# A change to a kernel

A Trainium2 kernel in raw Bass. Each change is traced through the code before it is run; then its result is given, and at the end why.

## The inputs

From the reference program:

~~~python
D_MODEL = 1024
BATCH = 1
SEQ = 256
DEPTH = 1
ATTN_HEADS = 8
ATTN_HEAD_DIM = 64
ATTN_WIDTH = ATTN_HEADS * ATTN_HEAD_DIM
MOBA_BLOCK = 256
MOBA_TOP_K = 3
Q_BLOCK = 128
MLSTM_HEADS = 4
MLSTM_HEAD_DIM = 128
MLSTM_WIDTH = MLSTM_HEADS * MLSTM_HEAD_DIM
MLSTM_CHUNK = 128
CONV_WIDTH = 4
FFN_HIDDEN = -(-8 * D_MODEL // (3 * 256)) * 256
NORM_EPS = 1e-6
IN_SPLITS = (ATTN_WIDTH, ATTN_WIDTH, ATTN_WIDTH,
             MLSTM_WIDTH, MLSTM_WIDTH, MLSTM_WIDTH, MLSTM_WIDTH,
             MLSTM_HEADS, MLSTM_HEADS, D_MODEL, D_MODEL)
IN_WIDTH = sum(IN_SPLITS)
kernel_name = 'hybrid_moba_mlstm_swiglu'
_drawn_inputs = setup_inputs
def setup_inputs(seed: int = 0) -> dict:
    key = jax.random.key(seed)
    ks = jax.random.split(key, 16)
    f32 = jnp.float32
    nrm = lambda k, shp: jax.random.normal(k, shp, f32)
    return {
        'x': nrm(ks[0], (BATCH, SEQ, D_MODEL)),
        'mix_norm_g': 1.0 + 0.02 * nrm(ks[1], (DEPTH, D_MODEL)),
        'w_in': nrm(ks[2], (DEPTH, D_MODEL, IN_WIDTH)) * D_MODEL ** -0.5,
        'conv_qk': nrm(ks[3], (DEPTH, CONV_WIDTH, 2 * MLSTM_WIDTH)) * CONV_WIDTH ** -0.5,
        'b_igate': 0.1 * nrm(ks[4], (DEPTH, MLSTM_HEADS)),
        'b_fgate': jnp.linspace(3.0, 6.0, MLSTM_HEADS, dtype=f32)[None, :] + 0.1 * nrm(ks[5], (DEPTH, MLSTM_HEADS)),
        'mlstm_norm_g': 1.0 + 0.02 * nrm(ks[6], (DEPTH, MLSTM_WIDTH)),
        'w_out_attn': nrm(ks[7], (DEPTH, ATTN_WIDTH, D_MODEL)) * ATTN_WIDTH ** -0.5,
        'w_out_mlstm': nrm(ks[8], (DEPTH, MLSTM_WIDTH, D_MODEL)) * MLSTM_WIDTH ** -0.5,
        'w_o': nrm(ks[9], (DEPTH, D_MODEL, D_MODEL)) * D_MODEL ** -0.5,
        'ffn_norm_g': 1.0 + 0.02 * nrm(ks[10], (DEPTH, D_MODEL)),
        'w_ffn_gate': nrm(ks[11], (DEPTH, D_MODEL, FFN_HIDDEN)) * D_MODEL ** -0.5,
        'w_ffn_up': nrm(ks[12], (DEPTH, D_MODEL, FFN_HIDDEN)) * D_MODEL ** -0.5,
        'w_ffn_down': nrm(ks[13], (DEPTH, FFN_HIDDEN, D_MODEL)) * FFN_HIDDEN ** -0.5,
        'final_norm_g': 1.0 + 0.02 * nrm(ks[14], (D_MODEL,)),
    }
def setup_inputs(seed=0):
    import zlib
    import numpy as np
    out = dict(_drawn_inputs(seed))
    spreads = {}
    factors = {'mix_norm_g': 2.738,
     'b_igate': 64.0,
     'mlstm_norm_g': 5.43,
     'ffn_norm_g': 4.402,
     'final_norm_g': 8.265}
    for name, (base, spread) in spreads.items():
        noise = np.random.default_rng([zlib.crc32(name.encode()), seed]).standard_normal(out[name].shape)
        drawn = base * np.exp(spread * noise) if base else spread * noise
        out[name] = jnp.asarray(drawn.astype(out[name].dtype))
    for name, factor in factors.items():
        out[name] = (out[name] * factor).astype(out[name].dtype)
    return out
~~~

## The kernel

This version passes the check below. Parts that the changes do not touch are left out, as marked.

~~~python
from contextlib import ExitStack
import concourse.bass as bass
from concourse import mybir
ALU = mybir.AluOpType
ACT = mybir.ActivationFunctionType
F32 = mybir.dt.float32
F32R = mybir.dt.float32r
BF16 = mybir.dt.bfloat16
P = 128
S = 256
T = S // P
D = 1024
KT = D // P
H_A, D_A = 8, 64
H_M, D_M = 4, 128
W_A, W_M = H_A * D_A, H_M * D_M
CONV = 4
F = 2816
EPS = 1e-6
MASKED = -1e30
LOWEST = -3.0e38
Q_A, K_A, V_A = 0, W_A, 2 * W_A
Q_M = 3 * W_A
K_M, V_M, O_M = Q_M + W_M, Q_M + 2 * W_M, Q_M + 3 * W_M
I_M = Q_M + 4 * W_M
G_A = I_M + 2 * H_M
G_M = G_A + D
CH = 2048
RAW = 3
RING = 6
BLOCKS = [Q_M, K_M, Q_A, K_A, V_A, V_M, O_M, G_A, G_A + 512, G_M, G_M + 512]
FEATURE_MAJOR = 4
GATES = 7
NB = len(BLOCKS)
C_OUT = 2 * NB
C_WO = C_OUT + 4
C_FFN = C_WO + 4
SETS = 3
PLAIN = 5
SUMS = ("T1", "T2", "T3", "T4")
QUARTERS = tuple(slice(D // 4 * n, D // 4 * (n + 1)) for n in range(4))
HALVES = (slice(0, D // 2), slice(D // 2, D))
WARM = 23
AHEAD = 4
def slot_of(c):
    return c % RING
def places():
    names = [("NG", 0), ("NU", 0), ("NG", 1), ("NU", 1), ("dN", 0), ("NG", 2), ("NU", 2)]
    for p in range(SETS):
        if p == 0:
            names += [("T1", p), ("B11", p), ("B22", p), ("dN", 1), ("T2", p), ("B21", p), ("T3", p)]
        else:
            names += [("T1", p), ("B11", p), ("B22", p), ("dA", p - 1), ("T2", p), ("dB", p - 1), ("T3", p), ("B21", p)]
        if p + 1 < SETS:
            names += [("dN", p + 2), ("T4", p), ("NG", p + 3), ("NU", p + 3)]
        else:
            names += [("T4", p), ("dN", p + 2), ("dA", p), ("dB", p)]
    return {name: C_FFN + n for n, name in enumerate(names)}
AT = places()
C_SETS = C_FFN + 4
def lo_place(name, p):
    return 2 * AT[name, p]
def sum_place(name, p):
    return 2 * AT[name, p] - 3
def sum_count(name, p):
    return 2 * p + (1 if name == "T1" else 2)
def grown_count(name, p):
    return 32 * p + (16 if name == "T2" else 32)
SUM_AHEAD = {AT[n, p] - 1: (n, p) for n, p in AT if n in ("T1", "T3")}
FORM = {c: form for form, c in AT.items()}
def landings():
    last = [max(c for c in range(C_SETS) if c % RAW == r) for r in range(RAW)]
    free = [(2 * c, "lo", c + 1) for c in last] + [(2 * C_FFN + 3, "normed", 4)]
    value = [c // RAW + 1 for c in last] + [0]
    where = {}
    def place(name, p, *uses):
        buf = min(range(RAW + 1), key=lambda n: free[n][0])
        value[buf] += 1
        where[name, p] = (buf, 16 * value[buf], *free[buf][1:])
        free[buf] = max((sum_place(n, p), "sum", sum_count(n, p)) if n in SUMS and made else
                        (lo_place(n, p), "lo", AT[n, p] + 1) for n, made in uses)
    for c in range(C_SETS, C_FFN + len(AT)):
        name, p = FORM[c]
        if name == "T1":
            place("B11", p, ("T1", True), ("B11", False))
            place("B12", p, ("T3", True))
            place("B22", p, ("T3", False))
        elif name not in SUMS + ("B11", "B22"):
            place(name, p, (name, False))
    return where
LANDED = landings()
def split_behind(c):
    name, p = FORM[c]
    if (name, p) == ("dN", 0):
        return [c + RING - 1, c + RING]
    if name != "NU":
        return [c + RING] if c + RING in FORM else []
    first = AT["T1", 0]
    if p == 0:
        return [c + RING - 1]
    if p == 1:
        return [first, first + 1]
    return [n for n in (c + RING - 1, c + RING) if n in FORM]
def set_column(p):
    return 768 + 768 * p
def plain_column(n):
    return 256 * n if n < 3 else 1280 + 768 * (n - 3)
def build(nc, x, mix_norm_g, w_in, conv_qk, b_igate, b_fgate, mlstm_norm_g, w_out_attn,
          w_out_mlstm, w_o, ffn_norm_g, w_ffn_gate, w_ffn_up, w_ffn_down, final_norm_g, out):
    x_d = x[0].rearrange("(t p) n -> p t n", p=P)
# ... lines 111 to 118 left out
    with ExitStack() as ctx:
        def sb(name, shape, dt=F32):
            return ctx.enter_context(nc.sbuf_tensor(name, shape, dt))
        def sem(name):
            return ctx.enter_context(nc.semaphore(name))
# ... lines 124 to 128 left out
        yT_hi = sb("yT_hi", [P, 8, S], F32R)
        yT_lo = sb("yT_lo", [P, 8, S], F32R)
        x_sb = sb("x_sb", [P, T * D])
        region_a = sb("region_a", [P, T * D])
        region_b = sb("region_b", [P, T * D])
        v_ml = sb("v_ml", [P, T * H_M * (D_M + 1)])
        at_v_att = nc.sbuf_base
        v_att = sb("v_att", [P, T * W_A])
        o_sb = sb("o_sb", [P, T * W_M])
# ... lines 138 to 143 left out
        hS = nc.alloc_sbuf_tensor_at("hS", [P, 2, 4, 512], F32R, offset=at_w_ml)
        assert nc.sbuf_base - at_w_ml == 2 * 4 * 512 * 4 and at_w_ml - at_v_att == CH * 4
        hid_n = sb("hid_n", [P, 512])
        ident = sb("ident", [P, P])
        gcol = sb("gcol", [P, KT])
        vcol = sb("vcol", [P, 36])
        sumsq = sb("sumsq", [P, 12])
# ... lines 151 to 171 left out
        gate0, up0, gate1, up1 = (region_a[:, 512 * n:512 * (n + 1)] for n in range(4))
# ... lines 173 to 193 left out
        pp = ctx.enter_context(nc.psum_tensor("pp", [P, 4, 512], F32))
        pa = ctx.enter_context(nc.psum_tensor("pa", [P, 4, 512], F32))
        xT = [pa[:, k % 4, k // 4 * S:(k // 4 + 1) * S] for k in range(KT)]
        def score_bank(p, e):
            return pa[:, 2 * (1 - p % 2) + e, :]
        def pT_of(p):
            if p % 2 == 0:
                return pT
            return (region_a, region_b)[p // 2][:, 0:768].rearrange("p (e n) -> p e n", e=2)
        def sums_of(h):
            n = D_M + 1
            if h == H_M - 1:
                return pa[:, 0:2, 2 * n:3 * n]
            return pa[:, (3, 0, 1)[h], 0:2 * n].rearrange("p (t n) -> p t n", t=T)
        va_first = pa[:, :, 384:512]
        def raw_of(buf):
            return w_raw3[:, :] if buf == RAW else w_raw[:, buf, :]
        def form_raw(name, p):
            if name in ("T1", "T2", "T4"):
                return region_b[:, :]
            return raw_of(LANDED["B22" if name == "T3" else name, p][0])
        def plain_banks(n):
            return (pp if n == 1 else pa)[:, 2:4, :]
        def plain_columns(n, name):
            first = slot_of(AT["NG", n]) < slot_of(AT["NU", n])
            return slice(0, 256) if first == (name == "NG") else slice(256, 512)
        def plain_yT(n):
            return 4 + 2 * (n % 2)
        def conv_in(ft):
            return pp[:, ft, 0:S] if ft < 4 else k_in[:, ft - 4, :]
        x_loaded = [sem(f"x_loaded{t}") for t in range(T)]
        gain_loaded = sem("gain_loaded")
# ... lines 226 to 237 left out
        chunk_loaded = [sem(f"chunk_loaded{s}") for s in range(RAW + 1)]
        hi_ready = sem("hi_ready")
        lo_ready = sem("lo_ready")
# ... lines 241 to 327 left out
        w_summed = sem("w_summed")
        w_grown = sem("w_grown")
        part_kept = sem("part_kept")
        part_added = sem("part_added")
        set_silu = sem("set_silu")
        set_prod = sem("set_prod")
        set_turned = sem("set_turned")
        set_hi_set = sem("set_hi_set")
        set_lo_set = sem("set_lo_set")
# ... lines 337 to 361 left out
        def ffn_source(name, p):
            if name in ("B11", "B12", "B21", "B22"):
                half = slice(0, 4) if name in ("B11", "B12") else slice(4, 8)
                return (gate_k if name in ("B11", "B21") else up_k)[:, half, set_column(p):set_column(p) + 512]
            if name in ("NG", "NU"):
                return (gate_k if name == "NG" else up_k)[:, :, plain_column(p):plain_column(p) + 256]
            row = plain_column(p) if name == "dN" else set_column(p) + (256 if name == "dB" else 0)
            return down_k[:, row // P:row // P + 2, :]
        def as_source(ap, src):
            return ap.rearrange("p (k n) -> p k n", n=src.shape[-1])
# ... lines 372 to 410 left out
        def _(pool):
            steps = [0]
            def link(ins):
                steps[0] += 1
                ins.then_inc(pool_step, 1)
                pool.wait_ge(pool_step, steps[0])
# ... lines 417 to 466 left out
            rsqrt(2)
            pool.wait_ge(x2_meansq_set, 1)
            nc.gpsimd.tensor_tensor(rstd[:, 3:4], meansq[:, 3:4], minus_half[:, 0:1], ALU.pow).then_inc(rstd_done, 1)
            def out_rsqrt(t):
                pool.wait_ge(x3_meansq_set[t], 1)
                nc.gpsimd.tensor_tensor(rstd[:, 4 + t:5 + t], meansq[:, 4 + t:5 + t], minus_half[:, 0:1],
                                        ALU.pow).then_inc(rstd_done, 1)
            def grow(name, p, src):
                behind = "T1" if name == "T2" else "T2"
                pool.wait_ge(lo_ready, AT[behind, p] + 1)
                if name == "T4":
                    pool.wait_ge(w_grown, grown_count("T2", p))
                nc.gpsimd.dma_start(as_source(region_b[:, :], src), src, accum_op=ALU.add).then_inc(w_grown, 16)
            for p in range(SETS):
                grow("T2", p, ffn_source("B22", p))
                grow("T4", p, ffn_source("B21", p))
            pool.wait_ge(gain_fin_loaded, 16)
            out_rsqrt(0)
            pool.wait_ge(x3_done[2], 1)
            nc.gpsimd.tensor_tensor(rb_t[:, 1, QUARTERS[0]], x_t[:, 1, QUARTERS[0]], gain_fin[:, QUARTERS[0]], ALU.mult
                                    ).then_inc(gained[2], 1)
            out_rsqrt(1)
        @block.scalar
        def _(act):
            def split_hi(c):
                act.wait_ge(chunk_loaded[c % RAW], 16 * (c // RAW + 1))
                if c >= RING:
                    act.wait_ge(chunk_used, c - RING + 1)
                nc.scalar.activation(w_hi[:, slot_of(c), :], w_raw[:, c % RAW, :], ACT.Copy).then_inc(hi_ready, 1)
            def square(n, h, wait, value):
                act.wait_ge(wait, value)
                if n > 2 or h:
                    act.wait_ge(sumsq_done, 2 * n + h - 4)
                half = slice(512 * h, 512 * (h + 1))
                nc.scalar.activation(o_sb[:, half], x_t[:, n % 2, half], ACT.Square, scale=D ** -0.5,
                                     accum_out=sumsq[:, 2 * n + h:2 * n + h + 1]).then_inc(sumsq_done, 1)
            def turn_hi(e, t, banks):
                for b in range(2):
                    act.wait_ge(turned, 2 * e + b + 1)
                    nc.scalar.activation(hT_hi[:, 4 * b:4 * b + 4, t * P:(t + 1) * P],
                                         banks[b].rearrange("p (k n) -> p k n", k=4), ACT.Copy).then_inc(hT_hi_set, 1)
# ... lines 508 to 518 left out
            def copy_k_in(h):
                act.wait_ge(chunk_used, 3 + h)
                nc.scalar.activation(k_in[:, 2 * h:2 * h + 2, :], pa[:, 2 * h:2 * h + 2, S:2 * S], ACT.Copy
                                     ).then_inc(k_in_rest, 1)
            def copy_rest(c):
                b, h = divmod(c, 2)
                act.wait_ge(chunk_used, c + 1)
                ft = 4 * (b - 2) + 2 * h
                nc.scalar.activation(qk_a[:, ft:ft + 2, :], pp[:, 2 * h:2 * h + 2, S:2 * S], ACT.Copy
                                     ).then_inc(qk_rest, 1)
# ... lines 529 to 535 left out
            def read_gate(b):
                n = b - GATES
                read_block(b, lambda t: (ra_t, rb_t)[n // 2][:, t, 512 * (n % 2):512 * (n % 2 + 1)], ACT.Sigmoid)
# ... lines 539 to 558 left out
            def ya_hi_second():
                act.wait_ge(pv_done, 4)
                nc.scalar.activation(yT_hi[:, 2:4, :], pa[:, 2, :].rearrange("p (f n) -> p f n", f=2), ACT.Copy
                                     ).then_inc(ya_hi_set, 2)
            def norm_half1(t):
                act.wait_ge(rstd_done, t + 1)
                nc.scalar.activation(rb_t[:, t, HALVES[1]], x_t[:, t, HALVES[1]], ACT.Copy, scale=rstd[:, t:t + 1]
                                     ).then_inc(half1_normed, 1)
            def xT_hi(k):
                act.wait_ge(turned, k + 1)
                nc.scalar.activation(hT_hi[:, k, :], xT[k], ACT.Copy, scale=gcol[:, k:k + 1]).then_inc(hT_hi_set, 1)
# ... lines 570 to 695 left out
            turn_hi(7, 1, (pp[:, 0, :], pp[:, 1, :]))
            def form_hi(c):
                name, p = FORM[c]
                if name in ("T1", "T3"):
                    act.wait_ge(w_summed, sum_count(name, p))
                elif name in SUMS:
                    act.wait_ge(w_grown, grown_count(name, p))
                else:
                    act.wait_ge(chunk_loaded[LANDED[name, p][0]], LANDED[name, p][1])
                act.wait_ge(chunk_used, c - RING + 1)
                nc.scalar.activation(w_hi[:, slot_of(c), :], form_raw(name, p), ACT.Copy).then_inc(hi_ready, 1)
            def plain_gate(n):
                act.wait_ge(chunk_used, AT["NU", n] + 1)
                nc.scalar.activation(hid_n[:, :].rearrange("p (t n) -> p t n", t=T),
                                     plain_banks(n)[:, :, plain_columns(n, "NG")], ACT.Silu).then_inc(plain_silu, 1)
            def plain_hi(n):
                act.wait_ge(plain_turned, n + 1)
                f = plain_yT(n)
                nc.scalar.activation(yT_hi[:, f:f + 2, :], pa[:, 3, :].rearrange("p (f n) -> p f n", f=2), ACT.Copy
                                     ).then_inc(plain_hi_set, 1)
            def keep(part, bank, name, p):
                act.wait_ge(chunk_used, AT[name, p] + 1)
                nc.scalar.activation(part, pa[:, bank, :], ACT.Copy).then_inc(part_kept, 1)
            nc.scalar.activation(sum4, pa[:, 0, :], ACT.Copy)
            act.wait_ge(hT_lo_set, 16)
            nc.scalar.activation(sum2, pp[:, 1, :], ACT.Copy).then_inc(h_copied, 1)
            form_hi(C_SETS)
            form_hi(C_SETS + 1)
            for c in range(C_FFN + 1, C_FFN + len(AT)):
# ... lines 725 to 727 left out
                if name == "NU":
                    if p == 1:
                        plain_hi(0)
                    elif p > 2:
                        act.wait_ge(set_turned, p - 2)
                        nc.scalar.activation(yT_hi[:, 0:4, :],
                                             pa[:, 0:2, :].rearrange("p b (f n) -> p (b f) n", f=2), ACT.Copy
                                             ).then_inc(set_hi_set, 1)
                    plain_gate(p)
                    if p == 0:
                        act.wait_ge(h_summed, 4)
                        nc.scalar.activation(hS[:, 0, :, :].rearrange("p f n -> p (f n)"), region_a[:, :], ACT.Copy
                                             ).then_inc(hS_hi_set, 1)
                elif name == "T1":
                    if p == 0:
                        act.wait_ge(hS_lo_set, 1)
                    keep(up1, 1, name, p)
                elif name == "B11":
                    keep(gate0, 0, name, p)
                elif name == "B22":
                    plain_hi(p + 2)
                elif name == "T2":
                    keep(up0, 0, name, p)
                elif name == "T4":
                    act.wait_ge(chunk_used, c + 1)
                    nc.scalar.activation(gate1, pa[:, 0, :], ACT.Silu).then_inc(set_silu, 1)
                elif name == "dN" and p == 0:
                    plain_hi(1)
                for n in split_behind(c):
                    form_hi(n)
                if name == ("B21" if p else "T3"):
                    act.wait_ge(part_added, 3 * p + 3)
                    nc.scalar.activation(gate0, gate0, ACT.Silu).then_inc(set_silu, 1)
            act.wait_ge(set_turned, SETS)
            nc.scalar.activation(yT_hi[:, 0:4, :], pa[:, 0:2, :].rearrange("p b (f n) -> p (b f) n", f=2), ACT.Copy
                                 ).then_inc(set_hi_set, 1)
            def out_square(n, ready, cols):
                act.wait_ge(ready, 1)
                if n:
                    act.wait_ge(x3_squares, n)
                nc.scalar.activation(o_sb[:, 0:cols.stop - cols.start], x_t[:, n // 2, cols], ACT.Square, scale=D ** -0.5,
                                     accum_out=sumsq[:, 8 + n:9 + n]).then_inc(x3_squares, 1)
            def out_scale(t, h, ready, gain_parts):
                act.wait_ge(gained[2 * t + h], gain_parts)
                act.wait_ge(rstd_done, 5 + t)
                nc.scalar.activation(rb_t[:, t, HALVES[h]], rb_t[:, t, HALVES[h]], ACT.Copy, scale=rstd[:, 4 + t:5 + t]
                                     ).then_inc(ready, 1)
# ... lines 775 to 788 left out
        def _(dve):
            steps = [0]
            def link(ins):
                steps[0] += 1
                ins.then_inc(dve_step, 1)
                dve.wait_ge(dve_step, steps[0])
            def split_lo(c):
                dve.wait_ge(hi_ready, c + 1)
                nc.vector.tensor_tensor(w_lo[:, slot_of(c), :], w_raw[:, c % RAW, :],
                                        w_hi[:, slot_of(c), :].bitcast(F32), ALU.subtract).then_inc(lo_ready, 1)
            def turn_lo(e, t, banks):
                for b, bank in enumerate(banks):
                    dve.wait_ge(hT_hi_set, 2 * e + b + 1)
                    part = (slice(None), slice(4 * b, 4 * b + 4), slice(t * P, (t + 1) * P))
                    nc.vector.tensor_tensor(hT_lo[part], bank.rearrange("p (k n) -> p k n", k=4),
                                            hT_hi[part].bitcast(F32), ALU.subtract).then_inc(hT_lo_set, 1)
# ... lines 805 to 817 left out
            def k_in_sum(h):
                dve.wait_ge(k_in_rest, h + 1)
                nc.vector.tensor_tensor(k_in[:, 2 * h:2 * h + 2, :], pa[:, 2 * h:2 * h + 2, 0:S],
                                        k_in[:, 2 * h:2 * h + 2, :], ALU.add).then_inc(k_in_set, 1)
            def qk_sum(c):
                b, h = divmod(c, 2)
                dve.wait_ge(qk_rest, c - 3)
                ft = 4 * (b - 2) + 2 * h
                nc.vector.tensor_tensor(qk_a[:, ft:ft + 2, :], pp[:, 2 * h:2 * h + 2, 0:S], qk_a[:, ft:ft + 2, :],
                                        ALU.add).then_inc(proj_free[h], 1)
            def score_w(h):
                dve.wait_ge(qk_m_done, h + 1)
                if h == 0:
                    dve.wait_ge(w_masked, 2)
                nc.vector.scalar_tensor_tensor(out=wm[:, h, :], in0=pa[:, h, 0:384], scalar=D_M ** -0.5,
                                               in1=wm[:, h, :], op0=ALU.mult, op1=ALU.mult).then_inc(w_ready, 1)
# ... lines 834 to 865 left out
            def ya_lo_second():
                dve.wait_ge(ya_hi_set, 4)
                nc.vector.tensor_tensor(yT_lo[:, 2:4, :], pa[:, 2, :].rearrange("p (f n) -> p f n", f=2),
                                        yT_hi[:, 2:4, :].bitcast(F32), ALU.subtract).then_inc(ya_lo_set, 2)
# ... lines 870 to 906 left out
            def residual(t, n, bank, done, value, ready):
                half = slice(512 * n, 512 * (n + 1))
                dve.wait_ge(done, value)
                nc.vector.tensor_tensor(x_t[:, t, half], bank, x_t[:, t, half], ALU.add).then_inc(ready, 1)
# ... lines 911 to 918 left out
            def xT_lo(k):
                dve.wait_ge(hT_hi_set, k + 1)
                nc.vector.scalar_tensor_tensor(out=hT_lo[:, k, :], in0=xT[k], scalar=gcol[:, k:k + 1],
                                               in1=hT_hi[:, k, :].bitcast(F32), op0=ALU.mult, op1=ALU.subtract
                                               ).then_inc(hT_lo_set, 1)
# ... lines 924 to 1116 left out
            nc.vector.tensor_tensor(sum1, pp[:, 0, :], sum2, ALU.subtract).then_inc(h_summed, 1)
            nc.vector.tensor_tensor(sum3, sum4, pp[:, 0, :], ALU.subtract).then_inc(h_summed, 1)
            dve.wait_ge(h_summed, 1)
            nc.vector.tensor_tensor(sum2, sum1, sum4, ALU.subtract).then_inc(h_summed, 1)
            dve.wait_ge(h_summed, 3)
            nc.vector.tensor_tensor(sum4, pa[:, 1, :], sum2, ALU.add).then_inc(h_summed, 1)
            def form_sum(name, p):
                first, second = ("B11" if name == "T1" else "B22"), "B12"
                dve.wait_ge(chunk_loaded[LANDED[second, p][0]], LANDED[second, p][1])
                if name == "T1":
                    dve.wait_ge(chunk_loaded[LANDED[first, p][0]], LANDED[first, p][1])
                    if p:
                        dve.wait_ge(lo_ready, AT["T4", p - 1] + 1)
                else:
                    dve.wait_ge(lo_ready, AT["B22", p] + 1)
                nc.vector.tensor_tensor(form_raw(name, p), raw_of(LANDED[first, p][0]), raw_of(LANDED[second, p][0]),
                                        ALU.add).then_inc(w_summed, 1)
            def form_lo(c):
                if c in SUM_AHEAD:
                    form_sum(*SUM_AHEAD[c])
                dve.wait_ge(hi_ready, c + 1)
                nc.vector.tensor_tensor(w_lo[:, slot_of(c), :], form_raw(*FORM[c]),
                                        w_hi[:, slot_of(c), :].bitcast(F32), ALU.subtract).then_inc(lo_ready, 1)
            def plain_product(n):
                dve.wait_ge(plain_silu, n + 1)
                hid = hid_n[:, :].rearrange("p (t n) -> p t n", t=T)
                nc.vector.tensor_tensor(hid, plain_banks(n)[:, :, plain_columns(n, "NU")], hid, ALU.mult).then_inc(plain_prod, 1)
            def plain_lo(n):
                dve.wait_ge(plain_hi_set, n + 1)
                f = plain_yT(n)
                nc.vector.tensor_tensor(yT_lo[:, f:f + 2, :], pa[:, 3, :].rearrange("p (f n) -> p f n", f=2),
                                        yT_hi[:, f:f + 2, :].bitcast(F32), ALU.subtract).then_inc(plain_lo_set, 1)
            def set_lo(p):
                dve.wait_ge(set_hi_set, p + 1)
                nc.vector.tensor_tensor(yT_lo[:, 0:4, :], pa[:, 0:2, :].rearrange("p b (f n) -> p (b f) n", f=2),
                                        yT_hi[:, 0:4, :].bitcast(F32), ALU.subtract).then_inc(set_lo_set, 1)
            def join(part, first, second, op, c, kept):
                dve.wait_ge(chunk_used, c + 1)
                dve.wait_ge(part_kept, kept)
                nc.vector.tensor_tensor(part, first, second, op).then_inc(part_added, 1)
            form_lo(C_SETS)
            form_lo(C_SETS + 1)
            for c in range(C_FFN + 1, C_FFN + len(AT)):
# ... lines 1160 to 1162 left out
                if name == "NU":
                    if p == 1:
                        plain_lo(0)
                    elif p > 2:
                        set_lo(p - 3)
                    plain_product(p)
                    if p == 0:
                        dve.wait_ge(hS_hi_set, 1)
                        nc.vector.tensor_tensor(hS[:, 1, :, :].rearrange("p f n -> p (f n)"), region_a[:, :],
                                                hS[:, 0, :, :].rearrange("p f n -> p (f n)").bitcast(F32),
                                                ALU.subtract).then_inc(hS_lo_set, 1)
                elif name == "dN" and p == 0:
                    plain_lo(1)
                elif name == "B22":
                    plain_lo(p + 2)
                elif name == "T3":
                    join(up0, pa[:, 1, :], up0, ALU.subtract, AT["B22", p], 3 * p + 3)
                    join(up1, up1, pa[:, 0, :], ALU.subtract, c, 3 * p + 1)
                    if p == 0:
                        join(gate0, pa[:, 2, :], gate0, ALU.add, AT["B21", p], 3 * p + 2)
                elif name == "B21" and p:
                    join(gate0, pa[:, 2, :], gate0, ALU.add, c, 3 * p + 2)
                elif name == "T4":
                    dve.wait_ge(set_silu, 2 * p + 1)
                    dve.wait_ge(part_added, 3 * p + 1)
                    nc.vector.tensor_tensor(gate0, gate0, up0, ALU.mult).then_inc(set_prod, 1)
                    dve.wait_ge(set_silu, 2 * p + 2)
                    dve.wait_ge(part_added, 3 * p + 2)
# ... lines 1191 to 1228 left out
        def _(pe):
# ... lines 1230 to 1247 left out
            def token_product(o, aT_hi, aT_lo, k, t, w, s, start, stop):
                tok = slice(t * P, (t + 1) * P)
                mm(o, aT_hi[:, k, tok], w_hi[:, s, w], start=start, stop=False)
                mm(o, aT_lo[:, k, tok], w_hi[:, s, w], start=False, stop=False)
                return mm(o, aT_hi[:, k, tok], w_lo[:, s, w], start=False, stop=stop)
# ... lines 1253 to 1489 left out
            def plain(n, t):
                tok = slice(t * P, (t + 1) * P)
                c = AT["NG", n]
                low, high = sorted((slot_of(c), slot_of(c + 1)))
                if n == 0:
                    pe.wait_ge(hT_lo_set, 14 + 2 * t)
                elif t == 0 and n > 2:
                    pe.wait_ge(part_added, 3 * (n - 2))
                elif t == 1 and n > 1:
                    pe.wait_ge(plain_lo_set, n)
                pe.wait_ge(lo_ready, c + 2)
                o = plain_banks(n)[:, t, :]
                for k in range(KT):
                    w = (slice(None), slice(low, high + 1, high - low), slice(256 * k, 256 * (k + 1)))
                    mm(o, hT_hi[:, k, tok], w_hi[w], start=(k == 0), stop=False)
                    mm(o, hT_lo[:, k, tok], w_hi[w], start=False, stop=False)
                    ins = mm(o, hT_hi[:, k, tok], w_lo[w], start=False, stop=(k == KT - 1))
                    if n == 0 and t == 0 and k == 4:
                        turn(rb_t[:, 1], (pp[:, 0, :], pp[:, 1, :]), 2)
                if t == 1:
                    ins.then_inc(chunk_used, 2)
            def plain_turn(n):
                pe.wait_ge(plain_prod, n + 1)
                for f in range(2):
                    for t in range(T):
                        ins = nc.tensor.transpose(pa[:, 3, f * S + t * P:f * S + (t + 1) * P],
                                                  hid_n[:, t * 256 + f * P:t * 256 + (f + 1) * P], ident[:, :])
                ins.then_inc(plain_turned, 1)
            def set_turn(p):
                pe.wait_ge(set_prod, 2 * p + 2)
                for f in range(4):
                    for t, part in enumerate((gate0, gate1)):
                        ins = nc.tensor.transpose(pa[:, f // 2, (f % 2) * S + t * P:(f % 2) * S + (t + 1) * P],
                                                  part[:, f * P:(f + 1) * P], ident[:, :])
                ins.then_inc(set_turned, 1)
            def down(name, p, tiles=(0, 1)):
                c = AT[name, p]
                y = {"dA": 0, "dB": 2, "dN": plain_yT(p)}[name]
                if name == "dN":
                    pe.wait_ge(plain_lo_set, p + 1)
                    if p == 0:
                        pe.wait_ge(h_summed, 4)
                else:
                    pe.wait_ge(set_lo_set, p + 1)
                pe.wait_ge(lo_ready, c + 1)
                for t in tiles:
                    if name == "dN" and p == 0 and t == 1:
                        pe.wait_ge(plain_prod, 2)
                    for k in range(2):
                        for n in range(2):
                            ins = token_product(pp[:, 2 * t + n, :], yT_hi, yT_lo, y + k, t,
                                                slice(1024 * k + 512 * n, 1024 * k + 512 * (n + 1)), slot_of(c),
                                                name == "dN" and p == 0 and k == 0, False)
                if 1 in tiles:
                    ins.then_inc(chunk_used, 1)
            def product(name, p, bank, a_hi, a_lo, start):
                c = AT[name, p]
                s = slot_of(c)
                pe.wait_ge(lo_ready, c + 1)
                o = pa[:, bank, :]
                for k in range(4):
                    w = slice(512 * k, 512 * (k + 1))
                    mm(o, a_hi[:, k, :], w_hi[:, s, w], start=(start and k == 0), stop=False, skip_group_check=True)
                    mm(o, a_lo[:, k, :], w_hi[:, s, w], start=False, stop=False, skip_group_check=True)
                    ins = mm(o, a_hi[:, k, :], w_lo[:, s, w], start=False, stop=(k == 3), skip_group_check=True)
                ins.then_inc(chunk_used, 1)
            def quarter(t, h):
                return tuple(part[:, 4 * h:4 * h + 4, t * P:(t + 1) * P] for part in (hT_hi, hT_lo))
            def summed(n):
                return tuple(hS[:, r, n, :].rearrange("p (k n) -> p k n", k=4) for r in range(2))
# ... lines 1560 to 1568 left out
            for p in range(SETS):
                if p == 0:
                    pe.wait_ge(hS_lo_set, 1)
                else:
                    pe.wait_ge(set_lo_set, p)
                product("T1", p, 1, *summed(0), True)
                product("B11", p, 0, *quarter(0, 0), True)
                plain_turn(p + 2)
                pe.wait_ge(part_kept, 3 * p + 1)
                product("B22", p, 1, *summed(2), False)
                if p == 0:
                    down("dN", 1)
                else:
                    down("dA", p - 1)
                pe.wait_ge(part_kept, 3 * p + 2)
                product("T2", p, 0, *summed(1), False)
                if p == 0:
                    product("B21", p, 2, *quarter(0, 1), True)
                else:
                    down("dB", p - 1)
                pe.wait_ge(part_kept, 3 * p + 3)
                product("T3", p, 0, *summed(3), False)
                if p:
                    product("B21", p, 2, *quarter(0, 1), True)
                if p + 1 < SETS:
                    down("dN", p + 2)
                pe.wait_ge(part_added, 3 * p + 2)
                product("T4", p, 0, *quarter(1, 1), False)
                if p + 1 < SETS:
                    plain(p + 3, 0)
                    set_turn(p)
                    plain(p + 3, 1)
                else:
                    down("dN", p + 2, (0,))
                    set_turn(p)
                    down("dN", p + 2, (1,))
                    down("dA", p)
            c = AT["dB", SETS - 1]
            pe.wait_ge(lo_ready, c + 1)
            for t in range(T):
                for o, start, cols in ((pp[:, 2 * t, :], False, HALVES[0]), (pp[:, 2 * t + 1, :], False, HALVES[1])
                                       ) if t == 0 else (
                        (pp[:, 2, :], False, HALVES[0]), (pp[:, 3, 0:256], False, QUARTERS[2]),
                        (pa[:, 0, 0:256], True, QUARTERS[3])):
                    for k in range(2):
                        ins = token_product(o, yT_hi, yT_lo, 2 + k, t,
                                            slice(1024 * k + cols.start, 1024 * k + cols.stop), slot_of(c),
                                            start and k == 0, k == 1)
                    ins.then_inc(ffn_out_done, 1)
_INS = ['x', 'mix_norm_g', 'w_in', 'conv_qk', 'b_igate', 'b_fgate', 'mlstm_norm_g', 'w_out_attn',
        'w_out_mlstm', 'w_o', 'ffn_norm_g', 'w_ffn_gate', 'w_ffn_up', 'w_ffn_down', 'final_norm_g']
def kernel(**inputs):
# ... lines 1621 to 1625 left out
    for name in _INS:
        a = np.ascontiguousarray(inputs[name])
        arrays[f"in_{name}"] = a
        args.append(nc.dram_tensor(f"in_{name}", a.shape, mybir.dt.from_np(a.dtype), kind="ExternalInput").ap())
    args.append(nc.dram_tensor("out_x", (1, S, D), F32, kind="ExternalOutput").ap())
# ... lines 1631 to 1633 left out
~~~

## The check

Each version is built for the chip and then run in the instruction-level simulator with its race detector on. The run must end, and the outputs must be finite and agree with the reference within bounds. A version can fail by a data race, a semaphore race, a deadlock, NaN or inf, wrong values, a read of memory that it has not written, or a refusal by the build. The simulator fills memory that was never written with NaN and refuses most reads of bytes that still belong to an earlier tile.

## Change 1, to the kernel above

~~~diff
--- before.py
+++ after.py
@@ -35,8 +35,8 @@
 C_OUT = 2 * NB
 C_WO = C_OUT + 4
 C_FFN = C_WO + 4
-SETS = 3
-PLAIN = 5
+SETS = 4
+PLAIN = 3
 SUMS = ("T1", "T2", "T3", "T4")
 QUARTERS = tuple(slice(D // 4 * n, D // 4 * (n + 1)) for n in range(4))
 HALVES = (slice(0, D // 2), slice(D // 2, D))
@@ -47,14 +47,10 @@
 def places():
     names = [("NG", 0), ("NU", 0), ("NG", 1), ("NU", 1), ("dN", 0), ("NG", 2), ("NU", 2)]
     for p in range(SETS):
-        if p == 0:
-            names += [("T1", p), ("B11", p), ("B22", p), ("dN", 1), ("T2", p), ("B21", p), ("T3", p)]
-        else:
-            names += [("T1", p), ("B11", p), ("B22", p), ("dA", p - 1), ("T2", p), ("dB", p - 1), ("T3", p), ("B21", p)]
-        if p + 1 < SETS:
-            names += [("dN", p + 2), ("T4", p), ("NG", p + 3), ("NU", p + 3)]
-        else:
-            names += [("T4", p), ("dN", p + 2), ("dA", p), ("dB", p)]
+        before, after = (("dN", 1), ("dN", 2)) if p == 0 else (("dA", p - 1), ("dB", p - 1))
+        names += [("T1", p), ("B11", p), ("B22", p), ("T2", p), before, ("T3", p)]
+        names += [after, ("B21", p), ("T4", p)] if p + 1 < SETS else [("B21", p), ("T4", p), after]
+    names += [("dA", SETS - 1), ("dB", SETS - 1)]
     return {name: C_FFN + n for n, name in enumerate(names)}
 AT = places()
 C_SETS = C_FFN + 4
@@ -63,10 +59,10 @@
 def sum_place(name, p):
     return 2 * AT[name, p] - 3
 def sum_count(name, p):
-    return 2 * p + (1 if name == "T1" else 2)
-def grown_count(name, p):
-    return 32 * p + (16 if name == "T2" else 32)
-SUM_AHEAD = {AT[n, p] - 1: (n, p) for n, p in AT if n in ("T1", "T3")}
+    return 3 * p + SUMS.index(name) + 1
+def grown(name, p):
+    return name == "T4" and p + 1 < SETS
+SUM_AHEAD = {AT[n, p] - 1: (n, p) for n, p in AT if n in SUMS and not grown(n, p) and (n, p) != ("T1", 0)}
 FORM = {c: form for form, c in AT.items()}
 def landings():
     last = [max(c for c in range(C_SETS) if c % RAW == r) for r in range(RAW)]
@@ -82,9 +78,9 @@
     for c in range(C_SETS, C_FFN + len(AT)):
         name, p = FORM[c]
         if name == "T1":
-            place("B11", p, ("T1", True), ("B11", False))
-            place("B12", p, ("T3", True))
-            place("B22", p, ("T3", False))
+            place("B11", p, ("T3", False))
+            place("B12", p, ("T1", False), ("T2", True))
+            place("B22", p, ("T2", True), ("B22", False))
         elif name not in SUMS + ("B11", "B22"):
             place(name, p, (name, False))
     return where
@@ -102,9 +98,9 @@
         return [first, first + 1]
     return [n for n in (c + RING - 1, c + RING) if n in FORM]
 def set_column(p):
-    return 768 + 768 * p
+    return 256 * PLAIN + 512 * p
 def plain_column(n):
-    return 256 * n if n < 3 else 1280 + 768 * (n - 3)
+    return 256 * n
 def build(nc, x, mix_norm_g, w_in, conv_qk, b_igate, b_fgate, mlstm_norm_g, w_out_attn,
           w_out_mlstm, w_o, ffn_norm_g, w_ffn_gate, w_ffn_up, w_ffn_down, final_norm_g, out):
     x_d = x[0].rearrange("(t p) n -> p t n", p=P)
@@ -131,7 +127,6 @@
         x_sb = sb("x_sb", [P, T * D])
         region_a = sb("region_a", [P, T * D])
         region_b = sb("region_b", [P, T * D])
-        v_ml = sb("v_ml", [P, T * H_M * (D_M + 1)])
         at_v_att = nc.sbuf_base
         v_att = sb("v_att", [P, T * W_A])
         o_sb = sb("o_sb", [P, T * W_M])
@@ -144,6 +139,7 @@
         hS = nc.alloc_sbuf_tensor_at("hS", [P, 2, 4, 512], F32R, offset=at_w_ml)
         assert nc.sbuf_base - at_w_ml == 2 * 4 * 512 * 4 and at_w_ml - at_v_att == CH * 4
         hid_n = sb("hid_n", [P, 512])
+        v_ml = sb("v_ml", [P, T * H_M * (D_M + 1)])
         ident = sb("ident", [P, P])
         gcol = sb("gcol", [P, KT])
         vcol = sb("vcol", [P, 36])
@@ -209,9 +205,9 @@
         def raw_of(buf):
             return w_raw3[:, :] if buf == RAW else w_raw[:, buf, :]
         def form_raw(name, p):
-            if name in ("T1", "T2", "T4"):
+            if name in ("T2", "T4"):
                 return region_b[:, :]
-            return raw_of(LANDED["B22" if name == "T3" else name, p][0])
+            return raw_of(LANDED[{"T1": "B12", "T3": "B11"}.get(name, name), p][0])
         def plain_banks(n):
             return (pp if n == 1 else pa)[:, 2:4, :]
         def plain_columns(n, name):
@@ -471,15 +467,11 @@
                 pool.wait_ge(x3_meansq_set[t], 1)
                 nc.gpsimd.tensor_tensor(rstd[:, 4 + t:5 + t], meansq[:, 4 + t:5 + t], minus_half[:, 0:1],
                                         ALU.pow).then_inc(rstd_done, 1)
-            def grow(name, p, src):
-                behind = "T1" if name == "T2" else "T2"
-                pool.wait_ge(lo_ready, AT[behind, p] + 1)
-                if name == "T4":
-                    pool.wait_ge(w_grown, grown_count("T2", p))
+            for p in range(SETS - 1):
+                pool.wait_ge(lo_ready, AT["T2", p] + 1)
+                pool.wait_ge(w_summed, sum_count("T3", p))
+                src = ffn_source("B21", p)
                 nc.gpsimd.dma_start(as_source(region_b[:, :], src), src, accum_op=ALU.add).then_inc(w_grown, 16)
-            for p in range(SETS):
-                grow("T2", p, ffn_source("B22", p))
-                grow("T4", p, ffn_source("B21", p))
             pool.wait_ge(gain_fin_loaded, 16)
             out_rsqrt(0)
             pool.wait_ge(x3_done[2], 1)
@@ -696,10 +688,10 @@
             turn_hi(7, 1, (pp[:, 0, :], pp[:, 1, :]))
             def form_hi(c):
                 name, p = FORM[c]
-                if name in ("T1", "T3"):
+                if grown(name, p):
+                    act.wait_ge(w_grown, 16 * (p + 1))
+                elif name in SUMS:
                     act.wait_ge(w_summed, sum_count(name, p))
-                elif name in SUMS:
-                    act.wait_ge(w_grown, grown_count(name, p))
                 else:
                     act.wait_ge(chunk_loaded[LANDED[name, p][0]], LANDED[name, p][1])
                 act.wait_ge(chunk_used, c - RING + 1)
@@ -713,6 +705,10 @@
                 f = plain_yT(n)
                 nc.scalar.activation(yT_hi[:, f:f + 2, :], pa[:, 3, :].rearrange("p (f n) -> p f n", f=2), ACT.Copy
                                      ).then_inc(plain_hi_set, 1)
+            def set_hi(p):
+                act.wait_ge(set_turned, p + 1)
+                nc.scalar.activation(yT_hi[:, 0:4, :], pa[:, 2:4, :].rearrange("p b (f n) -> p (b f) n", f=2), ACT.Copy
+                                     ).then_inc(set_hi_set, 1)
             def keep(part, bank, name, p):
                 act.wait_ge(chunk_used, AT[name, p] + 1)
                 nc.scalar.activation(part, pa[:, bank, :], ACT.Copy).then_inc(part_kept, 1)
@@ -728,11 +724,6 @@
                 if name == "NU":
                     if p == 1:
                         plain_hi(0)
-                    elif p > 2:
-                        act.wait_ge(set_turned, p - 2)
-                        nc.scalar.activation(yT_hi[:, 0:4, :],
-                                             pa[:, 0:2, :].rearrange("p b (f n) -> p (b f) n", f=2), ACT.Copy
-                                             ).then_inc(set_hi_set, 1)
                     plain_gate(p)
                     if p == 0:
                         act.wait_ge(h_summed, 4)
@@ -741,11 +732,17 @@
                 elif name == "T1":
                     if p == 0:
                         act.wait_ge(hS_lo_set, 1)
+                    else:
+                        act.wait_ge(set_prod, 2 * p)
                     keep(up1, 1, name, p)
                 elif name == "B11":
+                    if p:
+                        act.wait_ge(set_turned, p)
                     keep(gate0, 0, name, p)
-                elif name == "B22":
-                    plain_hi(p + 2)
+                    if p == 0:
+                        plain_hi(2)
+                    else:
+                        set_hi(p - 1)
                 elif name == "T2":
                     keep(up0, 0, name, p)
                 elif name == "T4":
@@ -755,12 +752,10 @@
                     plain_hi(1)
                 for n in split_behind(c):
                     form_hi(n)
-                if name == ("B21" if p else "T3"):
+                if name == "B21":
                     act.wait_ge(part_added, 3 * p + 3)
                     nc.scalar.activation(gate0, gate0, ACT.Silu).then_inc(set_silu, 1)
-            act.wait_ge(set_turned, SETS)
-            nc.scalar.activation(yT_hi[:, 0:4, :], pa[:, 0:2, :].rearrange("p b (f n) -> p (b f) n", f=2), ACT.Copy
-                                 ).then_inc(set_hi_set, 1)
+            set_hi(SETS - 1)
             def out_square(n, ready, cols):
                 act.wait_ge(ready, 1)
                 if n:
@@ -1121,16 +1116,25 @@
             dve.wait_ge(h_summed, 3)
             nc.vector.tensor_tensor(sum4, pa[:, 1, :], sum2, ALU.add).then_inc(h_summed, 1)
             def form_sum(name, p):
-                first, second = ("B11" if name == "T1" else "B22"), "B12"
-                dve.wait_ge(chunk_loaded[LANDED[second, p][0]], LANDED[second, p][1])
+                first = {"T1": "B11", "T2": "B22", "T3": "B11", "T4": "B21"}[name]
+                dve.wait_ge(chunk_loaded[LANDED[first, p][0]], LANDED[first, p][1])
+                part = raw_of(LANDED[first, p][0])
                 if name == "T1":
-                    dve.wait_ge(chunk_loaded[LANDED[first, p][0]], LANDED[first, p][1])
+                    dve.wait_ge(chunk_loaded[LANDED["B12", p][0]], LANDED["B12", p][1])
+                    nc.vector.tensor_tensor(form_raw(name, p), part, form_raw(name, p), ALU.add).then_inc(w_summed, 1)
+                elif name == "T2":
+                    dve.wait_ge(w_summed, sum_count("T1", p))
                     if p:
                         dve.wait_ge(lo_ready, AT["T4", p - 1] + 1)
+                    nc.vector.tensor_tensor(form_raw(name, p), part, form_raw("T1", p), ALU.add).then_inc(w_summed, 1)
+                elif name == "T3":
+                    dve.wait_ge(w_summed, sum_count("T2", p))
+                    dve.wait_ge(lo_ready, AT["B11", p] + 1)
+                    nc.vector.tensor_tensor(form_raw(name, p), region_b[:, :], part, ALU.subtract).then_inc(w_summed, 1)
                 else:
-                    dve.wait_ge(lo_ready, AT["B22", p] + 1)
-                nc.vector.tensor_tensor(form_raw(name, p), raw_of(LANDED[first, p][0]), raw_of(LANDED[second, p][0]),
-                                        ALU.add).then_inc(w_summed, 1)
+                    dve.wait_ge(w_summed, sum_count("T3", p))
+                    dve.wait_ge(lo_ready, AT["T2", p] + 1)
+                    nc.vector.tensor_tensor(form_raw(name, p), part, region_b[:, :], ALU.add).then_inc(w_summed, 1)
             def form_lo(c):
                 if c in SUM_AHEAD:
                     form_sum(*SUM_AHEAD[c])
@@ -1148,7 +1152,7 @@
                                         yT_hi[:, f:f + 2, :].bitcast(F32), ALU.subtract).then_inc(plain_lo_set, 1)
             def set_lo(p):
                 dve.wait_ge(set_hi_set, p + 1)
-                nc.vector.tensor_tensor(yT_lo[:, 0:4, :], pa[:, 0:2, :].rearrange("p b (f n) -> p (b f) n", f=2),
+                nc.vector.tensor_tensor(yT_lo[:, 0:4, :], pa[:, 2:4, :].rearrange("p b (f n) -> p (b f) n", f=2),
                                         yT_hi[:, 0:4, :].bitcast(F32), ALU.subtract).then_inc(set_lo_set, 1)
             def join(part, first, second, op, c, kept):
                 dve.wait_ge(chunk_used, c + 1)
@@ -1163,24 +1167,24 @@
                 if name == "NU":
                     if p == 1:
                         plain_lo(0)
-                    elif p > 2:
-                        set_lo(p - 3)
+                        form_sum("T1", 0)
                     plain_product(p)
-                    if p == 0:
+                    if p == 1:
                         dve.wait_ge(hS_hi_set, 1)
                         nc.vector.tensor_tensor(hS[:, 1, :, :].rearrange("p f n -> p (f n)"), region_a[:, :],
                                                 hS[:, 0, :, :].rearrange("p f n -> p (f n)").bitcast(F32),
                                                 ALU.subtract).then_inc(hS_lo_set, 1)
                 elif name == "dN" and p == 0:
                     plain_lo(1)
-                elif name == "B22":
-                    plain_lo(p + 2)
+                elif name == "B11":
+                    if p == 0:
+                        plain_lo(2)
+                    else:
+                        set_lo(p - 1)
                 elif name == "T3":
                     join(up0, pa[:, 1, :], up0, ALU.subtract, AT["B22", p], 3 * p + 3)
                     join(up1, up1, pa[:, 0, :], ALU.subtract, c, 3 * p + 1)
-                    if p == 0:
-                        join(gate0, pa[:, 2, :], gate0, ALU.add, AT["B21", p], 3 * p + 2)
-                elif name == "B21" and p:
+                elif name == "B21":
                     join(gate0, pa[:, 2, :], gate0, ALU.add, c, 3 * p + 2)
                 elif name == "T4":
                     dve.wait_ge(set_silu, 2 * p + 1)
@@ -1493,8 +1497,6 @@
                 low, high = sorted((slot_of(c), slot_of(c + 1)))
                 if n == 0:
                     pe.wait_ge(hT_lo_set, 14 + 2 * t)
-                elif t == 0 and n > 2:
-                    pe.wait_ge(part_added, 3 * (n - 2))
                 elif t == 1 and n > 1:
                     pe.wait_ge(plain_lo_set, n)
                 pe.wait_ge(lo_ready, c + 2)
@@ -1519,7 +1521,7 @@
                 pe.wait_ge(set_prod, 2 * p + 2)
                 for f in range(4):
                     for t, part in enumerate((gate0, gate1)):
-                        ins = nc.tensor.transpose(pa[:, f // 2, (f % 2) * S + t * P:(f % 2) * S + (t + 1) * P],
+                        ins = nc.tensor.transpose(pa[:, 2 + f // 2, (f % 2) * S + t * P:(f % 2) * S + (t + 1) * P],
                                                   part[:, f * P:(f + 1) * P], ident[:, :])
                 ins.then_inc(set_turned, 1)
             def down(name, p, tiles=(0, 1)):
@@ -1569,40 +1571,35 @@
             for p in range(SETS):
                 if p == 0:
                     pe.wait_ge(hS_lo_set, 1)
+                product("T1", p, 1, *summed(0), True)
+                if p:
+                    pe.wait_ge(set_silu, 2 * p)
+                product("B11", p, 0, *quarter(0, 0), True)
+                if p == 0:
+                    plain_turn(2)
                 else:
-                    pe.wait_ge(set_lo_set, p)
-                product("T1", p, 1, *summed(0), True)
-                product("B11", p, 0, *quarter(0, 0), True)
-                plain_turn(p + 2)
+                    set_turn(p - 1)
                 pe.wait_ge(part_kept, 3 * p + 1)
                 product("B22", p, 1, *summed(2), False)
+                pe.wait_ge(part_kept, 3 * p + 2)
+                product("T2", p, 0, *summed(1), False)
                 if p == 0:
                     down("dN", 1)
                 else:
                     down("dA", p - 1)
-                pe.wait_ge(part_kept, 3 * p + 2)
-                product("T2", p, 0, *summed(1), False)
-                if p == 0:
-                    product("B21", p, 2, *quarter(0, 1), True)
-                else:
-                    down("dB", p - 1)
                 pe.wait_ge(part_kept, 3 * p + 3)
                 product("T3", p, 0, *summed(3), False)
-                if p:
-                    product("B21", p, 2, *quarter(0, 1), True)
-                if p + 1 < SETS:
-                    down("dN", p + 2)
+                if p == 0:
+                    down("dN", 2)
+                elif p + 1 < SETS:
+                    down("dB", p - 1)
+                product("B21", p, 2, *quarter(0, 1), True)
                 pe.wait_ge(part_added, 3 * p + 2)
                 product("T4", p, 0, *quarter(1, 1), False)
-                if p + 1 < SETS:
-                    plain(p + 3, 0)
-                    set_turn(p)
-                    plain(p + 3, 1)
-                else:
-                    down("dN", p + 2, (0,))
-                    set_turn(p)
-                    down("dN", p + 2, (1,))
-                    down("dA", p)
+            down("dB", SETS - 2, (0,))
+            set_turn(SETS - 1)
+            down("dB", SETS - 2, (1,))
+            down("dA", SETS - 1)
             c = AT["dB", SETS - 1]
             pe.wait_ge(lo_ready, c + 1)
             for t in range(T):
~~~

### Trace

1. The hunks, in order.
 - `SETS` 3→4, `PLAIN` 5→3. `places()` gets a new chunk order.
 - `sum_count`, `grown` and `SUM_AHEAD` are redefined. `landings()` gets new lifetimes for B11, B12 and B22.
 - `set_column` and `plain_column` change.
 - `v_ml` is declared after `hid_n`.
 - `form_raw`: T1 lives in B12's buffer, T3 in B11's, T2 and T4 in `region_b`.
 - Pool: only T4 of p<3 is a DMA accumulate (`w_grown`).
 - ACT: `form_hi` waits; new `set_hi` reading pa banks 2:4; new waits at T1 and B11; silu after B21; last `set_hi`.
 - DVE: `form_sum` has four forms; `set_lo` reads pa 2:4; `hS` low part moves to NU1; joins move.
 - PE: `plain` loses a wait; `set_turn` writes pa 2:4; set loop and tail are reordered.

2. Columns. Plain covers 0..767, sets 768+512p, the last ending at 768+2048=2816=F. For p=3, dB starts at row 2304+256=2560 and ends at 2816. All in bounds.

3. Chunk numbers, with C_FFN=30.
 - NG0 30, NU0 31, NG1 32, NU1 33, dN0 34, NG2 35, NU2 36.
 - p=0: T1 37, B11 38, B22 39, T2 40, dN1 41, T3 42, dN2 43, B21 44, T4 45.
 - p=1: T1 46 … T2 49, dA0 50, T3 51, dB0 52, B21 53, T4 54. p=2: 55..63.
 - p=3: T1 64, B11 65, B22 66, T2 67, dA2 68, T3 69, B21 70, T4 71, dB2 72, dA3 73, dB3 74.
 PE's calls follow this order, the tail included. `split_behind` gives 36 at NU0, 37/38 at NU1, 39/40 at dN0, 41/42 at NU2, 43 at T1, then c+6 up to 68→74, assuming the NG steps are skipped in left-out lines 725-727 and 1160-1162. Each chunk is then formed once, in order.

4. Do the sum counts agree? The sums run T1,0 (explicit at NU1), T2,0 before lo 39, T3,0 before lo 41, T1,1 before lo 45, and so on, ending with T4,3 before lo 70. Values 1, 2, 3, 4 … 12, 13; `sum_count("T4",3)`=9+4=13. They agree.

5. Do the formulas hold? T1=B11+B12 in place; T2=B22+T1 in `region_b`; T3=T2−B11=B22+B12, written over B11 after `lo_ready` 39; T4=T2+B21. These equal the old sums. The Pool DMA waits on T2's low split and on T3's sum, the last readers of `region_b`. T2,1 waits `lo_ready` 46, hence T4,0's split, which followed `w_grown`. No unordered access there.

6. Landings by hand, buffer (free place).
 - Start: 0 (66), 1 (62), 2 (64), 3 (63). dN0→1, NG2→3, NU2→2.
 - B11,0→0 until 84; B12,0→1 until 77; B22,0→3 until 78. dN1→2, dN2→1, B21→3.
 - B11,1→2 (free 82), B12,1→0 (84), B22,1→1 (86); the T1,1 sum is at place 89.
 - Last set: B11→1 (118), B12→3 (120), T1,3 sum at 125; B21→3 (131), T4,3 sum at 137.
 Could a sum wait for a load that waits for a later split? No: every release place precedes its consumer. T1,0 at NU1 needs B12 in buffer 1, released by `lo_ready` 35, reached by the `form_lo(C_SETS)` ahead of the loop. The loader's own lines are partly left out.

7. pa bank 0. `B11,p` starts over it after `set_silu` 2p, so gate1's silu of the previous set has read it. T2 waits `part_kept` 3p+2, T3 waits 3p+3, and T4 waits `part_added` 3p+2, the `up1` join. Bank 1: T1 of the next set follows that same wait, which covers the `up0` join (3p+1), VectorE being strict FIFO. Both are ordered.

8. pa banks 2 and 3. For p=0, `plain_turn(2)` waits `plain_prod` 3, after both engines read them. `set_turn(p-1)` waits `set_prod` 2p; the first product needed the silu, which needed `part_added` 3p (B21 join on bank 2). `B21,p` restarts bank 2 after `down("dA", p-1)`, whose `set_lo_set` wait covers `set_lo(p-1)`. Closed by that wait.

9. Gate and up tiles. `keep(up1…)` waits `set_prod` 2p; `keep(gate0…)` waits `set_turned` p. PE issues `set_turn(p-1)` before waiting `part_kept` 3p+1, so there is no cycle. For p=0, up1 waits `hS_lo_set`, and DVE reaches that at NU1 before any T1 step.

10. yT_hi[:, 0:4] reuse. `set_hi(1)` comes at B11 of p=2, behind `chunk_used` 57; dA0 (50) and dB0 (52) are finished. `set_hi(2)` comes behind `chunk_used` 66; dA1 (59) and dB1 (61) are finished. What of `set_hi(3)`? PE's tail is
 `down("dB", SETS - 2, (0,))`, `set_turn(SETS - 1)`, `down("dB", SETS - 2, (1,))`.
 The middle call increments `set_turned` to 4. The call after it reads `yT_hi` and `yT_lo` with y=2: tiles 2 and 3, tokens 128..255, contents of set 2.
 ACT's `set_hi(SETS - 1)` waits only `set_turned` 4, then writes `yT_hi[:, 0:4, :]`, tiles 2 and 3 and all 256 tokens.

11. Does some earlier ACT wait cover dB2? Its `chunk_used` increment to 73 comes only with tile 1. ACT's last printed `chunk_used` waits are 72 at T4 (71) and 69 for `form_hi(74)`; the steps for 72, 73 and 74 have no branch and an empty `split_behind`. The three shared loop lines left out are untouched by the diff and would have to hold such a wait for chunk 72; nothing printed suggests it. DVE's `set_lo(3)` has the same exposure on `yT_lo`: it waits on `set_hi_set` 4, and no later count is printed around it. Its call lies in left-out lines.

12. Was the old tail exposed? It split `dN, p+2`, which reads `plain_yT(4)`=4, tiles 4 and 5, outside 0:4; the old dA and dB of the previous set were used before T3 (their `chunk_used` precedes ACT's T4 wait). The new tail puts dB of the previous set where dN stood, so this is a new overlap. PE's wait before dB2 is `set_lo_set` 3, long satisfied, and does not hold ACT back. Nor does anything in PE wait for ACT between `set_turn(3)` and tile 1, so the write and the 12 matmuls of tile 1 are concurrent.

13. Remaining places. `v_ml` moves without changing the total; the assert `at_w_ml - at_v_att == CH * 4` involves only tensors between those marks. Its aliases in left-out lines cannot be judged. The new operands are F32 SBUF or PSUM with at most one PSUM input, legal for VectorE. Each `w_grown` DMA is alone in flight.

14. Weighing. No cycle, bad count or refused operand appears before the tail. The fault is that ACT's overwrite of `yT_hi` tiles 2 and 3 is ordered only after `set_turn(3)`, while dB2's second token tile still has to read them. The missing order holds on every schedule, so a race detector should report it; wrong values would be only its consequence. The forecast is a data race on `yT_hi` (or on `yT_lo` alike).

Verdict before the run: it fails with a data race (chance of passing: 5 in 100).

### Result

The version failed with a data race.

~~~text
RaceCondition: Single-core race (core 0)
WRITE(yT_hi) without proper synchronization with prior op READ(yT_hi) which is PE instruction #1739, but this WRITE is only synchronized with PE instructions through #1733.
Prior Instruction I-3435 :  PE Matmult out=[dt.float32@pp_set+1536:[[2048, 128], [1, 512]]] in=[dt.float32r@w_lo_set+512:[[12288, 128], [1, 512]], dt.float32r@yT_hi_set+640:[[2048, 128], [1, 128]]] start_tensor_calc=False stop_tensor_calc=False tile_size=(128, 128) tile_position=(0, 0) 
Current Instruction I-754 : ACT Activation wait:S[set_turned]>=4 out=[dt.float32r@yT_hi_set:[[2048, 128], [1, 1024]]] in=[dt.float32@pa_set+1024:[[2048, 128], [1, 1024]], 0, 1, 0] func=ActivationFunctionType.Copy  update:S[set_hi_set]++1
~~~

## Trying a fix

Step 10 found it. Synchronization through PE #1733 fits the end of `set_turn(3)`; READ #1739, with `yT_hi` offset 640 and output `pp` offset 1536, is in dB2's second token tile. I-754 is `set_hi(3)`. ACT must also wait for dB2's `chunk_used` increment to 73.

~~~diff
--- before.py
+++ after.py
@@ -756,4 +756,5 @@
                     act.wait_ge(part_added, 3 * p + 3)
                     nc.scalar.activation(gate0, gate0, ACT.Silu).then_inc(set_silu, 1)
+            act.wait_ge(chunk_used, AT["dB", SETS - 2] + 1)
             set_hi(SETS - 1)
             def out_square(n, ready, cols):
~~~

Count 73 arrives with the last matmul of dB2, so ACT's write follows all its reads; `set_lo(3)` follows through `set_hi_set` 4. PE needs nothing from the last `set_hi` before that matmul, so no cycle forms, and dA3's increment to 74 is ordered after the wait through `set_lo_set`. The remaining risk is a second fault in the left-out tail or in an alias of the moved `v_ml`. A pass is likely. Chance of passing: 83 in 100.

The patched version passed the check.

The pass confirms that the added wait, the patch's one line, removes the race, and no second fault showed; the patched version was not run on a chip. The patch cures the fault without excess order, since the write covers tiles that dB2 reads until its last matmul. It gives up the overlap of ACT's last `set_hi` with dB2's second half. Issuing `set_turn(SETS - 1)` after that half would order the write as well; that was not run.

## Why change 1 failed

A semaphore covers only what precedes its increment: `set_turned` says that the transposes are done, and nothing of reads that PE issues after them. That unordered accesses are refused comes from the message. Before the change the product split there read tiles 4 and 5.

A chip is exposed too: the Trainium skill's architecture page calls unsynchronised access to the same memory by independent engines a real hazard. Nothing shown tests that on a chip.

The trace in hindsight. The forecast was right, by the right cause. Steps 10 and 11 decided it.

Step 6 is false in "T4,3 sum at 137": `sum_place` gives 2 × 71 − 3 = 139. The landing of B21 at 131 stands.

Step 11 rested on the left-out loop lines having no wait for chunk 72; the message settles this for ACT. The same exposure of `yT_lo` is likely but not named. In the patched version `set_lo(3)` is held too, since it waits for `set_hi_set` 4. Step 3 rested on left-out lines for skipping the NG steps.

To carry over. When an instruction is placed after an increment, compare the bytes it accesses with those accessed by the engine that waits for that increment. Where they overlap and one of the two writes, something else must order them.
